# A change to a kernel

A Trainium2 kernel in Tile. Each change is traced through the code before it is run; then its result is given, and at the end why.

## The inputs

From the reference program:

~~~python
D_MODEL = 2048
BATCH = 1
SEQ = 256
DEPTH = 1
D_MIX = D_MODEL
DA_WIDTH = D_MIX // 2
DA_HEADS = 8
DA_HEAD_V = DA_WIDTH // DA_HEADS
DA_HEAD_QK = DA_HEAD_V // 2
GLA_WIDTH = D_MIX - DA_WIDTH
GLA_HEADS = 4
GLA_KEY_DIM = GLA_WIDTH // 2
GLA_HEAD_K = GLA_KEY_DIM // GLA_HEADS
GLA_HEAD_V = GLA_WIDTH // GLA_HEADS
GLA_GATE_RANK = 16
GLA_GATE_NORMALIZER = 16.0
GLA_CHUNK = 64
Q_BLOCK = 128
D_FF = ((8 * D_MODEL // 3 + 255) // 256) * 256
CONV_WIDTH = 3
NORM_EPS = 1e-6
N_MOD = 6
PROJ_SIZES = (DA_WIDTH, DA_WIDTH, DA_WIDTH,
              GLA_KEY_DIM, GLA_KEY_DIM, GLA_WIDTH,
              GLA_WIDTH, GLA_GATE_RANK)
N_PROJ = sum(PROJ_SIZES)
PROJ_SPLITS = tuple(int(s) for s in np.cumsum(PROJ_SIZES)[:-1])
kernel_name = "hybrid_diffattn_gla_convffn_adaln"
_drawn_inputs = setup_inputs
def setup_inputs(seed: int = 0) -> dict:
    key = jax.random.key(seed)
    ks = jax.random.split(key, 20)
    n = jax.random.normal
    f = jnp.float32
    return {
        "x": n(ks[0], (BATCH, SEQ, D_MODEL), f),
        "c": n(ks[1], (BATCH, D_MODEL), f),
        "w_ada": n(ks[2], (DEPTH, D_MODEL, N_MOD * D_MODEL), f) * D_MODEL ** -0.5,
        "b_ada": n(ks[3], (DEPTH, N_MOD * D_MODEL), f) * 0.02,
        "g_mix_norm": 1.0 + 0.02 * n(ks[4], (DEPTH, D_MODEL), f),
        "w_in": n(ks[5], (DEPTH, D_MODEL, N_PROJ), f) * D_MODEL ** -0.5,
        "diff_lambda": 0.1 * n(ks[6], (DEPTH, 4, DA_HEAD_QK), f),
        "g_diff_subln": 1.0 + 0.02 * n(ks[7], (DEPTH, DA_HEAD_V), f),
        "w_gk_up": n(ks[8], (DEPTH, GLA_GATE_RANK, GLA_KEY_DIM), f) * GLA_GATE_RANK ** -0.5,
        "b_gk": 0.02 * n(ks[9], (DEPTH, GLA_KEY_DIM), f),
        "g_gla_norm": 1.0 + 0.02 * n(ks[10], (DEPTH, GLA_HEAD_V), f),
        "w_o": n(ks[11], (DEPTH, D_MIX, D_MODEL), f) * D_MIX ** -0.5,
        "g_ffn_norm": 1.0 + 0.02 * n(ks[12], (DEPTH, D_MODEL), f),
        "w_up": n(ks[13], (DEPTH, D_MODEL, 2 * D_FF), f) * D_MODEL ** -0.5,
        "w_conv": n(ks[14], (DEPTH, CONV_WIDTH, D_FF), f) * CONV_WIDTH ** -0.5,
        "b_conv": 0.02 * n(ks[15], (DEPTH, D_FF), f),
        "w_down": n(ks[16], (DEPTH, D_FF, D_MODEL), f) * D_FF ** -0.5,
        "g_final": 1.0 + 0.02 * n(ks[17], (D_MODEL,), f),
    }
def setup_inputs(seed=0):
    import zlib
    import numpy as np
    out = dict(_drawn_inputs(seed))
    spreads = {}
    factors = {'g_mix_norm': 4.398,
     'g_diff_subln': 62.624,
     'b_gk': 23.42,
     'g_gla_norm': 31.189,
     'g_ffn_norm': 13.275,
     'b_conv': 21.309,
     'g_final': 23.784}
    for name, (base, spread) in spreads.items():
        noise = np.random.default_rng([zlib.crc32(name.encode()), seed]).standard_normal(out[name].shape)
        drawn = base * np.exp(spread * noise) if base else spread * noise
        out[name] = __import__('jax').numpy.asarray(drawn.astype(out[name].dtype))
    for name, factor in factors.items():
        out[name] = (out[name] * factor).astype(out[name].dtype)
    return out
~~~

## The kernel

This version passes the check below.

~~~python
import math
from contextlib import ExitStack
import concourse.bass as bass
from concourse import mybir
from concourse._compat import with_exitstack
F32 = mybir.dt.float32
F32R = mybir.dt.float32r
BF16 = mybir.dt.bfloat16
U8 = mybir.dt.uint8
AF = mybir.ActivationFunctionType
ALU = mybir.AluOpType
AX = mybir.AxisListType
P = 128
T = 256
NTB = T // P
D = 2048
KT = D // P
KGROUPS = (2, 4, 4, 6)
DA_HEADS = 8
GLA_HEADS = 4
D_FF = 5632
NCH = D_FF // 512
FT = D_FF // P
EPS = 1e-6
DA_SCALE = 64 ** -0.5
GLA_SCALE = 128 ** -0.5
LAM_INIT = 0.8 - 0.6 * math.exp(-0.3 * 0)
NLEV = 7
R_LAST, S_GLA, S_DA, R_WO, R_SP, R_UP = 0.4, 3, 5, 0.5, 0.5, 0.15
NSP = 4
C_DQ, C_DK, C_DV, C_GQ, C_GK, C_GV, C_GG, C_LOW = 0, 1024, 2048, 3072, 3584, 4096, 5120, 6144
@with_exitstack
def tile_decoder_layer(
    ctx: ExitStack, tc, x, c, w_ada, b_ada, g_mix_norm, w_in, diff_lambda, g_diff_subln,
    w_gk_up, b_gk, g_gla_norm, w_o, g_ffn_norm, w_up, w_conv, b_conv, w_down, g_final, out,
):
    nc = tc.nc
    PSUM = bass.MemoryType.PSUM
    V, A, G, PE = nc.vector, nc.scalar, nc.gpsimd, nc.tensor
    const = ctx.enter_context(tc.tile_pool(name="const", bufs=1))
    xpool = ctx.enter_context(tc.tile_pool(name="xpool", bufs=1))
    accp = ctx.enter_context(tc.tile_pool(name="accp", bufs=2))
    stage = ctx.enter_context(tc.tile_pool(name="stage", bufs=1))
    ktp = ctx.enter_context(tc.tile_pool(name="ktp", bufs=8))
    RAW, WH, WL = 5, 3, 3
    w_ada_v = w_ada[0].rearrange("(kt p) n -> p kt n", p=P)
    w_in_v = w_in[0].rearrange("(kt p) n -> p kt n", p=P)
    w_o_v = w_o[0].rearrange("(kt p) n -> p kt n", p=P)
    w_up_v = w_up[0].rearrange("(kt p) n -> p kt n", p=P)
    w_down_v = w_down[0].rearrange("(kt p) n -> p kt n", p=P)
    def kt_tile(name):
        return ktp.tile([P, 2, 2, T], F32R, tag="kt", name=name)
    bg, credit, rate = [], [0.0], [0.0]
    def step():
        while bg:
            if next(bg[0][1], "end") != "end":
                return
            bg.pop(0)
    def drain(name):
        while any(n == name for n, _ in bg):
            step()
    def load_unit(view, kt, c0):
        credit[0] += rate[0]
        while credit[0] >= 1.0:
            credit[0] -= 1.0
            step()
        raw = stage.tile([P, 2, 512], F32, tag="raw", name="raw", bufs=RAW)
        nc.sync.dma_start(out=raw, in_=view[:, kt:kt + 2, c0:c0 + 512])
        h = stage.tile([P, 2, 512], F32R, tag="wh", name="wh", bufs=WH)
        l = stage.tile([P, 2, 512], F32R, tag="wl", name="wl", bufs=WL)
        A.activation(h, raw, AF.Copy)
        V.tensor_tensor(l, raw, h, op=ALU.subtract)
        return h, l
    def b_block(ps, view, c0, kts, xt, first, last):
        for kt in kts[::2]:
            h, l = load_unit(view, kt, c0)
            for j in range(2):
                k = kt + j
                for m in range(4):
                    ms = slice(m * P, (m + 1) * P)
                    for i, (w, xx) in enumerate(((h, 0), (h, 1), (l, 0))):
                        PE.matmul(
                            ps[:, m * T:(m + 1) * T], w[:, j, ms], xt[k][:, xx, :],
                            start=(first and k == kts[0] and m % 2 == 0 and i == 0),
                            stop=(last and k == kts[-1] and m % 2 == 1 and i == 2),
                            skip_group_check=True,
                        )
    def a_block(ps, view, c0, kts, xt, first, last, tbs=(0, 1)):
        for kt in kts[::2]:
            h, l = load_unit(view, kt, c0)
            for j in range(2):
                k = kt + j
                for tb in tbs:
                    tsl = slice(tb * P, (tb + 1) * P)
                    for i, (w, xx) in enumerate(((h, 0), (l, 0), (h, 1))):
                        PE.matmul(
                            ps[:, tb * 512:(tb + 1) * 512], xt[k][:, xx, tsl], w[:, j, :],
                            start=(first and k == kts[0] and i == 0),
                            stop=(last and k == kts[-1] and i == 2),
                            skip_group_check=True,
                        )
    ident = const.tile([P, P], F32, name="ident")
    G.memset(ident, 0.0)
    G.affine_select(out=ident, in_=ident, compare_op=ALU.not_equal, fill=1.0, base=0,
                    pattern=[[-1, P]], channel_multiplier=1)
    ones = const.tile([P, P], F32, name="ones")
    V.memset(ones, 1.0)
    EPSN = {P: 0, T: 1, D: 2}
    epsn = const.tile([P, 3], F32, name="epsn")
    for n, i in EPSN.items():
        V.memset(epsn[:, i:i + 1], n * EPS)
    def exp_ln_tables():
        tc.keep_in_program_order(A.preload_act_table_set("natural_log_exp_and_others"))
    def rsqrt_m2(dst, src, n, t):
        A.activation(dst, src, AF.Ln, bias=epsn[:, EPSN[n]:EPSN[n] + 1])
        A.activation(dst, dst, AF.Exp, scale=-0.5)
        V.tensor_tensor(t, dst, dst, op=ALU.mult)
        V.scalar_tensor_tensor(t, src, n * EPS, t, op0=ALU.add, op1=ALU.mult)
        V.scalar_tensor_tensor(dst, t, -3.0, dst, op0=ALU.add, op1=ALU.mult)
    vecs = [c[0], g_mix_norm[0], g_ffn_norm[0]]
    cols = const.tile([P, 3 * KT], F32, name="cols")
    bcol = const.tile([P, 6 * KT], F32, name="bcol")
    nconv = const.tile([P, 4, FT], F32, name="nconv")
    xT = xpool.tile([P, KT, T], F32, name="xT")
    s2 = const.tile([P, KT], F32, name="s2")
    sh2 = const.tile([P, KT], F32, name="sh2")
    gt1 = const.tile([P, KT], F32, name="gt1")
    gt2 = const.tile([P, KT], F32, name="gt2")
    w_ada4 = w_ada_v.rearrange("p kt (s n) -> p kt s n", n=D)
    CK, GM, GF = 0, KT, 2 * KT
    def ada_gen(segs, width, c0, finish, psp):
        n = width * len(segs)
        acc = accp.tile([P, n], F32, tag="acc", name="acc")
        for kt in range(KT):
            raw = stage.tile([P, n], F32, tag="raw", name="raw_a", bufs=RAW)
            if len(segs) > 1:
                nc.sync.dma_start(out=raw.rearrange("p (a b) -> p a b", a=2),
                                  in_=w_ada4[:, kt, segs[0]:segs[1] + 1, c0:c0 + width])
            else:
                nc.sync.dma_start(out=raw, in_=w_ada4[:, kt, segs[0], c0:c0 + width])
            if kt == 0:
                V.tensor_scalar(acc, raw, cols[:, CK:CK + 1], None, op0=ALU.mult)
            else:
                V.scalar_tensor_tensor(acc, raw, cols[:, CK + kt:CK + kt + 1], acc,
                                       op0=ALU.mult, op1=ALU.add)
            yield
        ps = psp().tile([P, 512], F32, tag="ms", name="ps_mod")
        for j in range(n // P):
            PE.matmul(ps[:, j:j + 1], acc[:, j * P:(j + 1) * P], ones[:, 0:1], start=True, stop=True)
        finish(ps)
        yield
    def mod_cols(s_out, sh_out, seg, g_off, k0, n):
        def finish(ps):
            a, b = k0, k0 + n
            V.tensor_tensor(sh_out[:, a:b], ps[:, 0:n], bcol[:, seg * KT + a:seg * KT + b], op=ALU.add)
            V.tensor_tensor(s_out[:, a:b], ps[:, n:2 * n],
                            bcol[:, (seg + 1) * KT + a:(seg + 1) * KT + b], op=ALU.add)
            V.scalar_tensor_tensor(s_out[:, a:b], s_out[:, a:b], 1.0, cols[:, g_off + a:g_off + b],
                                   op0=ALU.add, op1=ALU.mult)
        return finish
    def gate_cols(dst, seg, hf):
        def finish(ps):
            V.tensor_tensor(dst[:, hf * 8:(hf + 1) * 8], ps[:, 0:8],
                            bcol[:, seg * KT + hf * 8:seg * KT + (hf + 1) * 8], op=ALU.add)
        return finish
    def norm_T(tmp, rst, s_col, sh_col, k0, name, gran):
        res = kt_tile(name)
        val = tmp.tile([P, 2, T], F32, tag="xv", name="xv", bufs=2)
        for j in range(0, 2, gran):
            js = slice(j, j + gran)
            V.tensor_tensor(val[:, js], xT[:, k0 + j:k0 + j + gran],
                            rst.unsqueeze(1).to_broadcast([P, gran, T]), op=ALU.mult)
            for i in range(j, j + gran):
                k = k0 + i
                A.activation(val[:, i], val[:, i], AF.Identity, scale=s_col[:, k:k + 1], bias=sh_col[:, k:k + 1])
            A.activation(res[:, 0, js], val[:, js], AF.Copy)
            V.tensor_tensor(res[:, 1, js], val[:, js], res[:, 0, js], op=ALU.subtract)
        return [res[:, :, i] for i in range(2)]
    p1 = ExitStack()
    c1 = p1.enter_context(tc.tile_pool(name="c1", bufs=1))
    prj = p1.enter_context(tc.tile_pool(name="prj", bufs=1))
    t1 = p1.enter_context(tc.tile_pool(name="t1", bufs=1))
    psm = p1.enter_context(tc.tile_pool(name="psm", bufs=2, space=PSUM))
    pss = p1.enter_context(tc.tile_pool(name="pss", bufs=4, space=PSUM))
    tc.keep_in_program_order(A.preload_act_table_set("silu_and_others"))
    colst = t1.tile([3 * KT, P], F32, tag="w4", name="colst", bufs=3)
    bst = t1.tile([6 * KT, P], F32, tag="w4", name="bst", bufs=3)
    for i, v in enumerate(vecs):
        (nc.sync, nc.scalar, nc.scalar)[i].dma_start(
            out=colst[i * KT:(i + 1) * KT], in_=v.rearrange("(r p) -> r p", p=P))
    nc.scalar.dma_start(out=bst, in_=b_ada[0].rearrange("(r p) -> r p", p=P))
    ps = pss.tile([P, 512], F32, tag="ms", name="ps_cols")
    PE.transpose(ps[:, 0:3 * KT], colst, ident[0:3 * KT, 0:3 * KT])
    V.tensor_copy(cols, ps[:, 0:3 * KT])
    A.activation(cols[:, CK:CK + KT], cols[:, CK:CK + KT], AF.Silu)
    exp_ln_tables()
    V.tensor_scalar(cols[:, GM:GM + 2 * KT], cols[:, GM:GM + 2 * KT], -0.5 * math.sqrt(D), None, op0=ALU.mult)
    ps = pss.tile([P, 512], F32, tag="ms", name="ps_bcol")
    PE.transpose(ps[:, 0:6 * KT], bst, ident[0:6 * KT, 0:6 * KT])
    A.activation(bcol, ps[:, 0:6 * KT], AF.Copy)
    xtok = [[ktp.tile([P, D // 2], F32, tag="kt", name=f"xtok{tb}{hf}") for hf in range(2)] for tb in range(NTB)]
    for tb in range(NTB):
        for hf in range(2):
            nc.scalar.dma_start(out=xtok[tb][hf], in_=x[0, tb * P:(tb + 1) * P, hf * 1024:(hf + 1) * 1024])
    rst1 = c1.tile([P, T], F32, name="rst1")
    rst2 = const.tile([P, T], F32, name="rst2")
    ps_r = pss.tile([P, 512], F32, tag="ms", name="ps_r")
    for tb in range(NTB):
        sq = t1.tile([P, D // 2], F32, tag="w4", name="sq", bufs=3)
        sqa = c1.tile([P, 4], F32, name="sqa", bufs=2)
        for hf in range(2):
            tc.keep_in_program_order(
                A.activation(sq, xtok[tb][hf], AF.Square, accum_out=sqa[:, hf:hf + 1]))
        V.tensor_tensor(sqa[:, 0:1], sqa[:, 0:1], sqa[:, 1:2], op=ALU.add)
        rsqrt_m2(sqa[:, 2:3], sqa[:, 0:1], D, sqa[:, 3:4])
        dg = t1.tile([P, P], F32, tag="w4", name="dg", bufs=3)
        V.tensor_scalar(dg, ident, sqa[:, 2:3], None, op0=ALU.mult)
        PE.matmul(ps_r[:, tb * P:(tb + 1) * P], ones, dg, start=True, stop=True)
    A.activation(rst1, ps_r[:, 0:T], AF.Copy)
    for k in range(0, KT, 2):
        ps = pss.tile([P, 512], F32, tag="ms", name="ps_xT")
        for j in range(2):
            for tb in range(NTB):
                PE.transpose(ps[:, j * T + tb * P:j * T + (tb + 1) * P],
                             xtok[tb][k // 8][:, (k % 8 + j) * P:(k % 8 + j + 1) * P], ident)
        A.activation(xT[:, k:k + 2], ps.rearrange("p (a b) -> p a b", b=T), AF.Copy)
    s1 = c1.tile([P, KT], F32, name="s1")
    sh1 = c1.tile([P, KT], F32, name="sh1")
    causal = c1.tile([P, NTB, T], BF16, name="causal")
    wlowh = c1.tile([P, KT, 16], F32R, name="wlowh")
    wlowl = c1.tile([P, KT, 16], F32R, name="wlowl")
    gdiff = c1.tile([P, P], F32, name="gdiff")
    ggla = c1.tile([P, T], F32, name="ggla")
    lam2 = c1.tile([P, 2], F32, name="lam2")
    neglam = c1.tile([P, 1], F32, name="neglam")
    identh = c1.tile([P, DA_HEADS, P], BF16, name="identh")
    cmat = c1.tile([P, NLEV + 2, P], F32R, name="cmat")
    masks = c1.tile([P, NLEV, P], U8, name="masks")
    lowT = c1.tile([32, T], F32, name="lowT")
    def setup_consts():
        dlam = t1.tile([P, 6, 64], F32, tag="w4", name="dlam", bufs=3)
        dl2 = dlam[:, 4:6]
        wlow = t1.tile([P, KT, 16], F32, tag="w4", name="wlow", bufs=3)
        cz = t1.tile([P, NTB, T], F32, tag="w4", name="cz", bufs=3)
        nc.scalar.dma_start(out=wlow, in_=w_in_v[:, :, C_LOW:C_LOW + 16])
        nc.scalar.dma_start(out=gdiff, in_=g_diff_subln[0].partition_broadcast(P))
        nc.scalar.dma_start(out=ggla, in_=g_gla_norm[0].partition_broadcast(P))
        nc.scalar.dma_start(out=dlam[:, 0:4], in_=diff_lambda[0].partition_broadcast(P))
        A.activation(wlowh, wlow, AF.Copy)
        V.tensor_tensor(wlowl, wlow, wlowh, op=ALU.subtract)
        V.tensor_scalar(gdiff, gdiff, -0.5 * (1.0 - LAM_INIT) * math.sqrt(P), None, op0=ALU.mult)
        V.tensor_scalar(ggla, ggla, -0.5 * GLA_SCALE * math.sqrt(T), None, op0=ALU.mult)
        G.memset(lowT, 1.0)
        V.tensor_tensor(dl2, dlam[:, 0:4:2], dlam[:, 1:4:2], op=ALU.mult)
        V.tensor_reduce(lam2, dl2, axis=AX.X, op=ALU.add)
        A.activation(lam2, lam2, AF.Exp)
        V.tensor_tensor(neglam, lam2[:, 1:2], lam2[:, 0:1], op=ALU.subtract)
        V.tensor_scalar(neglam, neglam, -LAM_INIT, None, op0=ALU.add)
        for tb in range(NTB):
            G.iota(cz[:, tb], pattern=[[1, T]], base=-tb * P, channel_multiplier=-1,
                   allow_small_or_imprecise_dtypes=True)
            G.affine_select(out=cz[:, tb], in_=cz[:, tb], compare_op=ALU.is_ge, fill=-1e30,
                            base=tb * P, pattern=[[-1, T]], channel_multiplier=1)
        V.tensor_copy(causal, cz)
        for h in range(DA_HEADS):
            V.tensor_scalar(identh[:, h], ident, 2.0 ** -(h + 1) / DA_SCALE, None, op0=ALU.mult)
        for l in range(NLEV + 2):
            cf = t1.tile([P, P], F32, tag="w4", name="cf", bufs=3)
            G.memset(cf, 1.0)
            if l < NLEV:
                h = 1 << l
                nb = P // (2 * h)
                v = cf.rearrange("p (n two h) -> p n two h", two=2, h=h)
                f, s = v[:, :, 0, :], v[:, :, 1, :]
                G.affine_select(out=s, in_=s, compare_op=ALU.is_ge, fill=0.0, base=h,
                                pattern=[[2 * h, nb], [1, h]], channel_multiplier=-1)
                G.affine_select(out=s, in_=s, compare_op=ALU.is_ge, fill=0.0, base=-h,
                                pattern=[[-2 * h, nb], [0, h]], channel_multiplier=1)
                G.affine_select(out=f, in_=f, compare_op=ALU.is_ge, fill=0.0, base=-1,
                                pattern=[[-2 * h, nb], [-1, h]], channel_multiplier=1)
                G.affine_select(out=f, in_=f, compare_op=ALU.is_ge, fill=0.0, base=h - 1,
                                pattern=[[2 * h, nb], [0, h]], channel_multiplier=-1)
            elif l == NLEV:
                G.affine_select(out=cf, in_=cf, compare_op=ALU.is_ge, fill=0.0, base=-1,
                                pattern=[[-1, P]], channel_multiplier=1)
            else:
                G.affine_select(out=cf, in_=cf, compare_op=ALU.is_ge, fill=0.0, base=0,
                                pattern=[[1, P]], channel_multiplier=-1)
            V.tensor_copy(cmat[:, l], cf)
        for l in range(NLEV):
            h = 1 << l
            nb = P // (2 * h)
            mf = t1.tile([P, P], F32, tag="w4", name="mf", bufs=3)
            G.memset(mf, 0.0)
            s = mf.rearrange("p (n two h) -> p n two h", two=2, h=h)[:, :, 1, :]
            G.memset(s, 1.0)
            G.affine_select(out=s, in_=s, compare_op=ALU.is_ge, fill=0.0, base=0,
                            pattern=[[-2 * h, nb], [0, h]], channel_multiplier=1)
            G.affine_select(out=s, in_=s, compare_op=ALU.is_ge, fill=0.0, base=h - 1,
                            pattern=[[2 * h, nb], [0, h]], channel_multiplier=-1)
            V.tensor_copy(masks[:, l], mf)
    BLOCKS = [
        ("gk", C_GK, True), ("gq", C_GQ, True), ("gv0", C_GV, False), ("gv1", C_GV + 512, False),
        ("gg0", C_GG, False), ("gg1", C_GG + 512, False),
        ("dq0", C_DQ, True), ("dk0", C_DK, True), ("dv0", C_DV, False),
        ("dq1", C_DQ + 512, True), ("dk1", C_DK + 512, True), ("dv1", C_DV + 512, False),
    ]
    pj = {n: prj.tile([P, 1024], F32, name=f"pj_{n}") for n, _, _ in BLOCKS}
    def silu_gates():
        for hp in range(2):
            A.activation(pj[f"gg{hp}"], pj[f"gg{hp}"], AF.Silu)
        exp_ln_tables()
        for hp in range(2):
            gv = pj[f"gg{hp}"].rearrange("p (a b) -> p a b", b=T)
            V.tensor_tensor(gv, gv, ggla.unsqueeze(1).to_broadcast([P, 4, T]), op=ALU.mult)
    lsh = c1.tile([P, NTB, 512], F32R, name="lsh")
    lsl = c1.tile([P, NTB, 512], F32R, name="lsl")
    def log_decay():
        wgk = t1.tile([32, 512], F32, tag="w4", name="wgk", bufs=3)
        G.memset(wgk, 0.0)
        nc.scalar.dma_start(out=wgk[0:16], in_=w_gk_up[0])
        nc.scalar.dma_start(out=wgk[16:17], in_=b_gk[0:1, :])
        for tb in range(NTB):
            ps = pss.tile([P, 512], F32, tag="ms", name="ps_z")
            PE.matmul(ps, lowT[:, tb * P:(tb + 1) * P], wgk, start=True, stop=True)
            e = t1.tile([P, 512], F32, tag="w4", name="lse", bufs=3)
            m = t1.tile([P, 512], F32, tag="w4", name="lsm", bufs=3)
            A.activation(e, ps, AF.Abs)
            V.tensor_scalar(m, ps, 0.0, None, op0=ALU.min)
            A.activation(e, e, AF.Exp, scale=-1.0)
            A.activation(e, e, AF.Ln, bias=1.0)
            V.tensor_tensor(m, m, e, op=ALU.subtract)
            A.activation(lsh[:, tb], m, AF.Copy)
            V.tensor_tensor(lsl[:, tb], m, lsh[:, tb], op=ALU.subtract)
    def finish_T(ps, dst, xi):
        n = ps.shape[1] // T
        pv = ps.rearrange("p (n t) -> p n t", t=T)
        A.activation(dst[:, 0, xi:xi + n], pv, AF.Copy)
        V.tensor_tensor(dst[:, 1, xi:xi + n], pv, dst[:, 0, xi:xi + n], op=ALU.subtract)
    def gla_a(hd):
        hp, hh = hd // 2, hd % 2
        if hd % 2 == 0:
            W = [t1.tile([P, 4, NTB, P], F32, tag=f"W{i}", name=f"W{i}") for i in range(2)]
        else:
            W = [ktp.tile([P, 4, NTB, P], F32, tag="kt", name=f"Wk{i}") for i in range(2)]
        hsl = slice(hd * P, (hd + 1) * P)
        for tb in range(NTB):
            for half in range(2):
                ps = pss.tile([P, 512], F32, tag="ms", name="ps_e")
                if half == 0:
                    parts = [(ps, cmat[:, 0:4])]
                else:
                    parts = [(ps[:, 0:384], cmat[:, 4:7]), (ps[:, 384:512], cmat[:, 7 + tb])]
                for pi, (po, cm) in enumerate(parts):
                    PE.matmul(po, lsh[:, tb, hsl], cm, start=(pi == 0), stop=False, skip_group_check=True)
                    PE.matmul(po, lsl[:, tb, hsl], cm, start=False, stop=(pi == len(parts) - 1),
                              skip_group_check=True)
                A.activation(W[half][:, :, tb], ps.rearrange("p (a b) -> p a b", b=P), AF.Exp, scale=1.0 / 16.0)
        qv = pj["gq"][:, hd * T:(hd + 1) * T]
        kv = pj["gk"][:, hd * T:(hd + 1) * T]
        for l in range(NLEV):
            h = 1 << l
            wl_ = W[l // 4][:, l % 4].rearrange("p a (n two h) -> p a n two h", two=2, h=h)
            for s, src in ((0, kv), (1, qv)):
                sv = src.rearrange("p (a n two h) -> p a n two h", a=2, two=2, h=h)
                V.tensor_tensor(wl_[:, :, :, s], wl_[:, :, :, s], sv[:, :, :, s], op=ALU.mult)
        for tb, src in ((0, kv), (1, qv)):
            V.tensor_tensor(W[1][:, 3, tb], W[1][:, 3, tb], src[:, tb * P:(tb + 1) * P], op=ALU.mult)
        return W
    def gla_b(hd, W, dst):
        hp, hh = hd // 2, hd % 2
        qv = pj["gq"][:, hd * T:(hd + 1) * T]
        kv = pj["gk"][:, hd * T:(hd + 1) * T]
        at = t1.tile([P, 3, P], F32, tag="at", name="at", bufs=2)
        for tb in range(NTB):
            ts_ = slice(tb * P, (tb + 1) * P)
            pa = pss.tile([P, 512], F32, tag="ms", name="ps_a")
            pb = pss.tile([P, 512], F32, tag="ms", name="ps_b")
            PE.matmul(pa[:, 0:P], kv[:, ts_], qv[:, ts_], start=True, stop=True)
            V.tensor_tensor(at[:, tb], pa[:, 0:P], ident, op=ALU.mult)
            for l in range(NLEV):
                pp = (pa if l < 3 else pb)[:, ((l + 1) % 4) * P:((l + 1) % 4 + 1) * P]
                PE.matmul(pp, W[l // 4][:, l % 4, tb], W[l // 4][:, l % 4, tb], start=True, stop=True)
                V.copy_predicated(at[:, tb], masks[:, l], pp)
        pc = pss.tile([P, 512], F32, tag="ms", name="ps_c")
        PE.matmul(pc[:, 0:P], W[1][:, 3, 0], W[1][:, 3, 1], start=True, stop=True)
        A.activation(at[:, 2], pc[:, 0:P], AF.Copy)
        po = pss.tile([P, 512], F32, tag="ms", name="ps_o")
        vt = pj[f"gv{hp}"]
        v0, v1 = (vt[:, tb * 512 + hh * T:tb * 512 + (hh + 1) * T] for tb in range(2))
        PE.matmul(po[:, 0:T], at[:, 0], v0, start=True, stop=True, skip_group_check=True)
        PE.matmul(po[:, T:2 * T], at[:, 2], v0, start=False, stop=False, skip_group_check=True)
        PE.matmul(po[:, T:2 * T], at[:, 1], v1, start=False, stop=True, skip_group_check=True)
        o = t1.tile([P, NTB, T], F32, tag="og", name="og", bufs=1)
        ss, rr, rt = (t1.tile([P, NTB], F32, tag=f"ogs{i}", name=f"ogs{i}", bufs=2) for i in range(3))
        sq = t1.tile([P, T], F32, tag="ogq", name="ogq", bufs=1)
        for tb in range(NTB):
            A.activation(sq, po[:, tb * T:(tb + 1) * T], AF.Square, scale=GLA_SCALE, accum_out=ss[:, tb:tb + 1])
        rsqrt_m2(rr, ss, T, rt)
        gt = pj[f"gg{hp}"]
        for tb in range(NTB):
            V.scalar_tensor_tensor(o[:, tb], po[:, tb * T:(tb + 1) * T], rr[:, tb:tb + 1],
                                   gt[:, tb * 512 + hh * T:tb * 512 + (hh + 1) * T],
                                   op0=ALU.mult, op1=ALU.mult)
        pt = pss.tile([P, 512], F32, tag="ms", name="ps_t")
        for i in range(2):
            for tb in range(NTB):
                PE.transpose(pt[:, i * T + tb * P:i * T + (tb + 1) * P], o[:, tb, i * P:(i + 1) * P], ident)
        finish_T(pt, dst, 0)
    def da_a(h):
        b, hb = h // 4, h % 4
        q, k = pj[f"dq{b}"], pj[f"dk{b}"]
        st = t1.tile([P, NTB, 8], F32, tag="st", name="st", bufs=3)
        pt = prj.tile([P, NTB, 2, T], F32, tag=("pj_gv0", "pj_gv1")[h % 2], name="pt")
        ps = [pss.tile([P, 512], F32, tag="ms", name=f"ps_s{m}") for m in range(2)]
        for m in range(2):
            rs = slice(m * 64, (m + 1) * 64)
            for tb in range(NTB):
                n = (tb + 1) * P
                pv = ps[m][:, tb * P:tb * P + n]
                PE.matmul(pv, identh[:, h], causal[:, tb, 0:n], start=(tb == 0), stop=False,
                          skip_group_check=True)
                PE.matmul(pv, q[rs, hb * T + tb * P:hb * T + (tb + 1) * P],
                          k[rs, hb * T:hb * T + n], start=False, stop=(tb == 1), skip_group_check=True)
            for tb in range(NTB):
                n = (tb + 1) * P
                V.tensor_reduce(st[:, tb, m:m + 1], ps[m][:, tb * P:tb * P + n], axis=AX.X, op=ALU.max)
            V.tensor_scalar(st[:, :, m:m + 1], st[:, :, m:m + 1], -DA_SCALE, None, op0=ALU.mult)
            for tb in range(NTB):
                n = (tb + 1) * P
                A.activation(pt[:, tb, m, 0:n], ps[m][:, tb * P:tb * P + n], AF.Exp, scale=DA_SCALE,
                             bias=st[:, tb, m:m + 1], accum_out=st[:, tb, 2 + m:3 + m])
        return st, pt
    def da_b(h, st, ptile, dst):
        b, hb = h // 4, h % 4
        v = pj[f"dv{b}"]
        pd_ps = pss.tile([P, 512], F32, tag="ms", name="ps_pd")
        V.reciprocal(st[:, :, 4:6], st[:, :, 2:4])
        V.scalar_tensor_tensor(st[:, :, 6:7], st[:, :, 5:6], neglam[:, 0:1], st[:, :, 2:3],
                               op0=ALU.mult, op1=ALU.mult)
        for tb in range(NTB):
            n = (tb + 1) * P
            V.scalar_tensor_tensor(ptile[:, tb, 0, 0:n], ptile[:, tb, 1, 0:n], st[:, tb, 6:7],
                                   ptile[:, tb, 0, 0:n], op0=ALU.mult, op1=ALU.add)
        for i, (tb, kb) in enumerate(((0, 0), (1, 0), (1, 1))):
            PE.transpose(pd_ps[:, i * P:(i + 1) * P], ptile[:, tb, 0, kb * P:(kb + 1) * P], ident)
        pdT = t1.tile([P, 3, P], F32, tag="at", name="pdT", bufs=2)
        A.activation(pdT, pd_ps[:, 0:384].rearrange("p (a b) -> p a b", b=P), AF.Copy)
        po = pss.tile([P, 512], F32, tag="ms", name="ps_od")
        v0, v1 = (v[:, tb * 512 + hb * P:tb * 512 + (hb + 1) * P] for tb in range(2))
        PE.matmul(po[:, 0:P], pdT[:, 0], v0, start=True, stop=True, skip_group_check=True)
        PE.matmul(po[:, P:2 * P], pdT[:, 1], v0, start=False, stop=False, skip_group_check=True)
        PE.matmul(po[:, P:2 * P], pdT[:, 2], v1, start=False, stop=True, skip_group_check=True)
        o = t1.tile([P, NTB, P], F32, tag="od", name="od", bufs=2)
        sq = t1.tile([P, P], F32, tag="odq", name="odq", bufs=1)
        ss, rr, rt = (t1.tile([P, NTB], F32, tag=f"ods{i}", name=f"ods{i}", bufs=2) for i in range(3))
        for tb in range(NTB):
            A.activation(sq, po[:, tb * P:(tb + 1) * P], AF.Square, scale=st[:, tb, 4:5],
                         accum_out=ss[:, tb:tb + 1])
        rsqrt_m2(rr, ss, P, rt)
        V.tensor_tensor(rr, rr, st[:, :, 4], op=ALU.mult)
        for tb in range(NTB):
            V.scalar_tensor_tensor(o[:, tb], po[:, tb * P:(tb + 1) * P], rr[:, tb:tb + 1], gdiff,
                                   op0=ALU.mult, op1=ALU.mult)
        pt = pss.tile([P, 512], F32, tag="ms", name="ps_ot")
        for tb in range(NTB):
            PE.transpose(pt[:, tb * P:(tb + 1) * P], o[:, tb], ident)
        finish_T(pt[:, 0:T], dst, hb % 2)
    psp = [pss]
    def get_ps():
        return psp[0]
    KG = [list(range(sum(KGROUPS[:g]), sum(KGROUPS[:g + 1]))) for g in range(len(KGROUPS))]
    for g, kts in enumerate(KG):
        for k0, n in [(k, min(4, kts[-1] + 1 - k)) for k in kts[::4]]:
            bg.append((f"ada1_{g}", ada_gen((0, 1), n * P, k0 * P, mod_cols(s1, sh1, 0, GM, k0, n), get_ps)))
    for hf in range(2):
        bg.append(("gt1", ada_gen((2,), 1024, hf * 1024, gate_cols(gt1, 2, hf), get_ps)))
    for g in range(4):
        bg.append((f"ada2_{g}", ada_gen((3, 4), 512, g * 512, mod_cols(s2, sh2, 3, GF, 4 * g, 4), get_ps)))
    for hf in range(2):
        bg.append(("gt2", ada_gen((5,), 1024, hf * 1024, gate_cols(gt2, 5, hf), get_ps)))
    def n_steps(name):
        return 17 * sum(n == name for n, _ in bg)
    def steps(n):
        for _ in range(n):
            step()
    mixT = [None] * (KT // 2)
    def gla():
        todo = None
        for hd in range(GLA_HEADS + 1):
            W = gla_a(hd) if hd < GLA_HEADS else None
            if todo:
                mixT[4 + todo[0]] = kt_tile(f"mixT{4 + todo[0]}")
                gla_b(*todo, mixT[4 + todo[0]])
            todo = (hd, W)
            steps(S_GLA)
    def da(b):
        todo = None
        for h in list(range(4 * b, 4 * b + 4)) + [None]:
            got = da_a(h) if h is not None else None
            if todo:
                ph = todo[0]
                if ph % 2 == 0:
                    mixT[ph // 2] = kt_tile(f"mixT{ph // 2}")
                da_b(*todo, mixT[ph // 2])
            todo = (h, *got) if got else None
            steps(S_DA)
    setup_consts()
    drain("ada1_0")
    hT = norm_T(t1, rst1, s1, sh1, 0, "hT0", 1)
    for g, kts in enumerate(KG):
        last = g == len(KG) - 1
        rate[0] = R_LAST if last else n_steps(f"ada1_{g + 1}") / (5.0 * len(kts)) + 0.01
        for bi, (n, c0, tr) in enumerate(BLOCKS):
            if not last and bi == 10:
                rate[0] = 0.0
                drain(f"ada1_{g + 1}")
                for k in KG[g + 1][::2]:
                    hT += norm_T(t1, rst1, s1, sh1, k, f"hT{k}", 2)
            ps = psm.tile([P, 1024], F32, tag="mm", name="ps_mm")
            (b_block if tr else a_block)(ps, w_in_v, c0, kts, hT, True, True)
            if g == 0:
                A.activation(pj[n], ps, AF.Copy)
            else:
                V.tensor_tensor(pj[n], ps, pj[n], op=ALU.add)
            if bi == 0:
                ps = pss.tile([P, 512], F32, tag="ms", name="ps_low")
                for k in kts:
                    for i, (w, xx) in enumerate(((wlowh, 0), (wlowh, 1), (wlowl, 0))):
                        PE.matmul(ps[0:16, 0:T], w[:, k, :], hT[k][:, xx, :],
                                  start=(k == kts[0] and i == 0), stop=(k == kts[-1] and i == 2))
                if g == 0:
                    A.activation(lowT[0:16], ps[0:16, 0:T], AF.Copy)
                else:
                    V.tensor_tensor(lowT[0:16], ps[0:16, 0:T], lowT[0:16], op=ALU.add)
                if last:
                    log_decay()
            if last and n == "gg1":
                silu_gates()
                gla()
            if last and n[:2] == "dv":
                da(int(n[2]))
    drain("gt1")
    KO = list(range(8, 16)) + list(range(0, 8))
    ps_q = pss.tile([P, 512], F32, tag="ms", name="ps_q")
    mix = [mixT[k // 2][:, :, k % 2] for k in range(KT)]
    def wo_part(nb, ps, a, b):
        b_block(ps, w_o_v, nb * 512, KO[a:b], mix, a == 0, b == KT)
        if b < KT:
            return
        for m in range(4):
            k = nb * 4 + m
            V.scalar_tensor_tensor(xT[:, k], ps[:, m * T:(m + 1) * T], gt1[:, k:k + 1], xT[:, k],
                                   op0=ALU.mult, op1=ALU.add)
            sq = t1.tile([P, T], F32, tag="ogq", name="sq2", bufs=1)
            A.activation(sq, xT[:, k], AF.Square)
            PE.matmul(ps_q[:, 0:T], ones, sq, start=(k == 0), stop=(k == KT - 1))
    rate[0] = R_WO
    po = [psm.tile([P, 1024], F32, tag="mm", name="ps_o") for _ in range(2)]
    for a, b in ((0, 12), (12, 16)):
        for nb in range(2):
            wo_part(nb, po[nb], a, b)
    for nb in range(2, 4):
        wo_part(nb, psm.tile([P, 1024], F32, tag="mm", name="ps_o"), 0, KT)
    rate[0] = 0.0
    drain("ada2_1")
    rt2 = t1.tile([P, T], F32, tag="ogq", name="rt2", bufs=1)
    rsqrt_m2(rst2, ps_q[:, 0:T], D, rt2)
    h2T = []
    for k in range(0, 8, 2):
        h2T += norm_T(t1, rst2, s2, sh2, k, f"h2T{k}", 1 if k == 0 else 2)
    for j in range(4):
        cst = t1.tile([FT, P], F32, tag="w4", name="cst", bufs=3)
        src = w_conv[0, j] if j < 3 else b_conv[0]
        nc.scalar.dma_start(out=cst, in_=src.rearrange("(r p) -> r p", p=P))
        ps = pss.tile([P, 512], F32, tag="ms", name="ps_cv")
        PE.transpose(ps[:, 0:FT], cst, ident[0:FT, 0:FT])
        A.activation(nconv[:, j], ps[:, 0:FT], AF.Copy)
    p1.close()
    actp = ctx.enter_context(tc.tile_pool(name="actp", bufs=1))
    t2 = ctx.enter_context(tc.tile_pool(name="t2", bufs=1))
    psm = ctx.enter_context(tc.tile_pool(name="psm2", bufs=3, space=PSUM))
    pss = ctx.enter_context(tc.tile_pool(name="pss2", bufs=2, space=PSUM))
    psp[0] = pss
    K0, K1 = list(range(8)), list(range(8, KT))
    spill = []
    rate[0] = R_SP
    for ch in range(NSP):
        sp = actp.tile([P, 2, 1024], F32, tag=f"act{ch}", name=f"spill{ch}")
        for i, base in enumerate((D_FF, 0)):
            ps = psm.tile([P, 1024], F32, tag="mm", name="ps_h")
            b_block(ps, w_up_v, base + ch * 512, K0, h2T, True, True)
            A.activation(sp[:, i], ps, AF.Copy)
        spill.append(sp)
    rate[0] = 0.0
    drain("ada2_3")
    for k in range(8, KT, 2):
        h2T += norm_T(t2, rst2, s2, sh2, k, f"h2T{k}", 2)
    act = []
    rate[0] = R_UP
    for ch in range(NCH):
        part = ch < NSP
        kts = K1 if part else K0 + K1
        psg = psm.tile([P, 1024], F32, tag="mm", name="ps_g")
        b_block(psg, w_up_v, D_FF + ch * 512, kts, h2T, True, True)
        if part:
            V.tensor_tensor(spill[ch][:, 0], psg, spill[ch][:, 0], op=ALU.add)
        gv = (spill[ch][:, 0] if part else psg).rearrange("p (m t) -> p m t", t=T)
        y = t2.tile([P, 4, T], F32, tag="w4", name="y", bufs=3)
        for m in range(4):
            f = ch * 4 + m
            A.activation(y[:, m], gv[:, m], AF.Identity, scale=nconv[:, 2, f:f + 1], bias=nconv[:, 3, f:f + 1])
            for s in (1, 2):
                V.scalar_tensor_tensor(y[:, m, s:T], gv[:, m, 0:T - s], nconv[:, 2 - s, f:f + 1], y[:, m, s:T],
                                       op0=ALU.mult, op1=ALU.add)
        A.activation(y, y, AF.Gelu)
        psu = psm.tile([P, 1024], F32, tag="mm", name="ps_u")
        b_block(psu, w_up_v, ch * 512, kts, h2T, True, True)
        if part:
            V.tensor_tensor(spill[ch][:, 1], psu, spill[ch][:, 1], op=ALU.add)
        uv = spill[ch][:, 1] if part else psu
        V.tensor_tensor(y, uv.rearrange("p (m t) -> p m t", t=T), y, op=ALU.mult)
        a = actp.tile([P, 2, 4, T], F32R, tag=f"act{ch}", name=f"act{ch}")
        A.activation(a[:, 0], y, AF.Copy)
        V.tensor_tensor(a[:, 1], y, a[:, 0], op=ALU.subtract)
        act += [a[:, :, m] for m in range(4)]
    gfin = [ktp.tile([P, D // 2], F32, tag="kt", name=f"gfin{hf}") for hf in range(2)]
    for hf in range(2):
        nc.scalar.dma_start(out=gfin[hf], in_=g_final[hf * 1024:(hf + 1) * 1024].partition_broadcast(P))
        A.activation(gfin[hf], gfin[hf], AF.Copy, scale=-0.5 * math.sqrt(D))
    z = [[ktp.tile([P, D // 2], F32, tag="kt", name=f"z{tb}{hf}") for hf in range(2)] for tb in range(NTB)]
    exp_ln_tables()
    ssq3 = const.tile([P, NTB, 4], F32, name="ssq3")
    ss3, rst3, rt3 = (const.tile([P, NTB], F32, name=n) for n in ("ss3", "rst3", "rt3"))
    KD = list(range(FT))
    for nb in range(4):
        ps = psm.tile([P, 1024], F32, tag="mm", name="ps_d")
        b_block(ps, w_down_v, nb * 512, KD, act, True, True)
        if nb == 0:
            rate[0] = 0.0
            drain("gt2")
        csl = slice(nb % 2 * 512, (nb % 2 + 1) * 512)
        for m in range(4):
            k = nb * 4 + m
            V.scalar_tensor_tensor(xT[:, k], ps[:, m * T:(m + 1) * T], gt2[:, k:k + 1], xT[:, k],
                                   op0=ALU.mult, op1=ALU.add)
        for tb in range(NTB):
            pt = pss.tile([P, 512], F32, tag="ms", name="ps_y")
            for m in range(4):
                PE.transpose(pt[:, m * P:(m + 1) * P], xT[:, nb * 4 + m, tb * P:(tb + 1) * P], ident)
            sq = t2.tile([P, 512], F32, tag="xv", name="sq3", bufs=2)
            A.activation(sq, pt, AF.Square, accum_out=ssq3[:, tb, nb:nb + 1])
            V.tensor_tensor(z[tb][nb // 2][:, csl], pt, gfin[nb // 2][:, csl], op=ALU.mult)
    for tb in range(NTB):
        V.tensor_reduce(ss3[:, tb:tb + 1], ssq3[:, tb], axis=AX.X, op=ALU.add)
        rsqrt_m2(rst3[:, tb:tb + 1], ss3[:, tb:tb + 1], D, rt3[:, tb:tb + 1])
        for hf in range(2):
            hs = slice(hf * 1024, (hf + 1) * 1024)
            zz = z[tb][hf]
            if hf == 0:
                V.tensor_scalar(zz, zz, rst3[:, tb:tb + 1], None, op0=ALU.mult)
            else:
                A.activation(zz, zz, AF.Copy, scale=rst3[:, tb:tb + 1])
            (nc.sync, nc.scalar)[hf].dma_start(out=out[0, tb * P:(tb + 1) * P, hs], in_=zz)
_INS = ['x', 'c', 'w_ada', 'b_ada', 'g_mix_norm', 'w_in', 'diff_lambda', 'g_diff_subln', 'w_gk_up', 'b_gk',
        'g_gla_norm', 'w_o', 'g_ffn_norm', 'w_up', 'w_conv', 'b_conv', 'w_down', 'g_final']
_OUTS = [((1, 256, 2048), 'float32')]
def kernel(**inputs):
    import numpy as _np
    import concourse.bacc as _bacc
    import concourse.tile as _tile
    from concourse import mybir as _mybir
    from concourse.bass_utils import run_bass_kernel_spmd as _run
    nc = _bacc.Bacc("TRN2", target_bir_lowering=False, num_devices=1)
    arrays, args = {}, []
    for name in _INS:
        a = _np.ascontiguousarray(inputs[name])
        arrays[f"in_{name}_dram"] = a
        args.append(nc.dram_tensor(f"in_{name}_dram", a.shape, _mybir.dt.from_np(a.dtype), kind="ExternalInput").ap())
    for i, (shape, dtype) in enumerate(_OUTS):
        dt = _mybir.dt.from_np(_np.dtype(dtype))
        args.append(nc.dram_tensor(f"out_{i}_dram", shape, dt, kind="ExternalOutput").ap())
    with _tile.TileContext(nc) as tc:
        tile_decoder_layer(tc, *args)
    r = _run(nc, [arrays], core_ids=[0])
    got = tuple(r.results[0][f"out_{i}_dram"] for i in range(len(_OUTS)))
    return got[0]
~~~

## The check

Each version is built for the chip and then run in the instruction-level simulator with its race detector on. The run must end, and the outputs must be finite and agree with the reference within bounds. A version can fail by a data race, a semaphore race, a deadlock, NaN or inf, wrong values, a read of memory that it has not written, or a refusal by the build. The simulator fills memory that was never written with NaN and refuses most reads of bytes that still belong to an earlier tile. Tile gives a tile its slot at its first write; tiles of one tag take their slots in the order in which the code first writes them, while other ready work may be reordered; a deadlock over slots is found when the kernel is built.

## Change 1, to the kernel above

~~~diff
--- before.py
+++ after.py
@@ -15,7 +15,7 @@
 NTB = T // P
 D = 2048
 KT = D // P
-KGROUPS = (2, 4, 4, 6)
+KGROUPS = (4, 6, 6)
 DA_HEADS = 8
 GLA_HEADS = 4
 D_FF = 5632
@@ -26,8 +26,9 @@
 GLA_SCALE = 128 ** -0.5
 LAM_INIT = 0.8 - 0.6 * math.exp(-0.3 * 0)
 NLEV = 7
-R_LAST, S_GLA, S_DA, R_WO, R_SP, R_UP = 0.4, 3, 5, 0.5, 0.5, 0.15
+R_LAST, S_GLA, S_DA, R_LATER, R_WO, R_SP, R_UP = 0.4, 3, 3, 0.4, 0.5, 0.5, 0.15
 NSP = 4
+PE_ADA = ()
 C_DQ, C_DK, C_DV, C_GQ, C_GK, C_GV, C_GG, C_LOW = 0, 1024, 2048, 3072, 3584, 4096, 5120, 6144
 @with_exitstack
 def tile_decoder_layer(
@@ -128,6 +129,33 @@
     gt2 = const.tile([P, KT], F32, name="gt2")
     w_ada4 = w_ada_v.rearrange("p kt (s n) -> p kt s n", n=D)
     CK, GM, GF = 0, KT, 2 * KT
+    sel = const.tile([P, 1], F32, name="sel")
+    V.memset(sel, 0.0)
+    for j in range(4):
+        V.memset(sel[32 * j:32 * j + 1], 1.0)
+    def ada_pe(segs, width, c0, finish, psp):
+        n = width * len(segs)
+        half = n // 2
+        ps = [psp().tile([P, 512], F32, tag="ms", name="ps_ada") for _ in range(2)]
+        for kt in range(KT):
+            raw = stage.tile([P, n], F32, tag="raw", name="raw_a", bufs=RAW)
+            nc.sync.dma_start(out=raw.rearrange("p (a b) -> p a b", a=2),
+                              in_=w_ada4[:, kt, segs[0]:segs[1] + 1, c0:c0 + width])
+            j = kt % 4
+            for i in range(2):
+                PE.matmul(ps[i][32 * j:32 * j + 32, 0:half],
+                          cols[:, CK + kt:CK + kt + 1].to_broadcast([P, 32]),
+                          raw[:, i * half:(i + 1) * half], start=(kt < 4), stop=(kt >= KT - 4),
+                          tile_position=(0, 32 * j), skip_group_check=True)
+            yield
+        acc = accp.tile([P, n], F32, tag="acc", name="acc_p")
+        for i in range(2):
+            A.activation(acc[:, i * half:(i + 1) * half], ps[i][:, 0:half], AF.Copy)
+        pc = psp().tile([P, 512], F32, tag="ms", name="ps_mod")
+        for j in range(n // P):
+            PE.matmul(pc[:, j:j + 1], acc[:, j * P:(j + 1) * P], sel, start=True, stop=True)
+        finish(pc)
+        yield
     def ada_gen(segs, width, c0, finish, psp):
         n = width * len(segs)
         acc = accp.tile([P, n], F32, tag="acc", name="acc")
@@ -303,8 +331,8 @@
         ("gk", C_GK, True), ("gq", C_GQ, True), ("gv0", C_GV, False), ("gv1", C_GV + 512, False),
         ("gg0", C_GG, False), ("gg1", C_GG + 512, False),
         ("dq0", C_DQ, True), ("dk0", C_DK, True), ("dv0", C_DV, False),
-        ("dq1", C_DQ + 512, True), ("dk1", C_DK + 512, True), ("dv1", C_DV + 512, False),
     ]
+    LATER = [("dq1", C_DQ + 512, True), ("dk1", C_DK + 512, True), ("dv1", C_DV + 512, False)]
     pj = {n: prj.tile([P, 1024], F32, name=f"pj_{n}") for n, _, _ in BLOCKS}
     def silu_gates():
         for hp in range(2):
@@ -339,10 +367,10 @@
         V.tensor_tensor(dst[:, 1, xi:xi + n], pv, dst[:, 0, xi:xi + n], op=ALU.subtract)
     def gla_a(hd):
         hp, hh = hd // 2, hd % 2
-        if hd % 2 == 0:
+        if hd != 1:
             W = [t1.tile([P, 4, NTB, P], F32, tag=f"W{i}", name=f"W{i}") for i in range(2)]
         else:
-            W = [ktp.tile([P, 4, NTB, P], F32, tag="kt", name=f"Wk{i}") for i in range(2)]
+            W = [prj.tile([P, 4, NTB, P], F32, tag=f"pj_{n}", name=f"W_{n}") for n in ("dk1", "dv1")]
         hsl = slice(hd * P, (hd + 1) * P)
         for tb in range(NTB):
             for half in range(2):
@@ -367,21 +395,27 @@
         for tb, src in ((0, kv), (1, qv)):
             V.tensor_tensor(W[1][:, 3, tb], W[1][:, 3, tb], src[:, tb * P:(tb + 1) * P], op=ALU.mult)
         return W
-    def gla_b(hd, W, dst):
+    def gla_b(hd, W):
         hp, hh = hd // 2, hd % 2
         qv = pj["gq"][:, hd * T:(hd + 1) * T]
         kv = pj["gk"][:, hd * T:(hd + 1) * T]
         at = t1.tile([P, 3, P], F32, tag="at", name="at", bufs=2)
-        for tb in range(NTB):
-            ts_ = slice(tb * P, (tb + 1) * P)
-            pa = pss.tile([P, 512], F32, tag="ms", name="ps_a")
-            pb = pss.tile([P, 512], F32, tag="ms", name="ps_b")
-            PE.matmul(pa[:, 0:P], kv[:, ts_], qv[:, ts_], start=True, stop=True)
-            V.tensor_tensor(at[:, tb], pa[:, 0:P], ident, op=ALU.mult)
-            for l in range(NLEV):
-                pp = (pa if l < 3 else pb)[:, ((l + 1) % 4) * P:((l + 1) % 4 + 1) * P]
-                PE.matmul(pp, W[l // 4][:, l % 4, tb], W[l // 4][:, l % 4, tb], start=True, stop=True)
-                V.copy_predicated(at[:, tb], masks[:, l], pp)
+        a01 = at[:, 0:2]
+        for e in range(0, NLEV + 1, 2):
+            ps = pss.tile([P, 512], F32, tag="ms", name="ps_a")
+            pv = ps.rearrange("p (e t n) -> p e t n", e=2, t=NTB)
+            for i in range(2):
+                for tb in range(NTB):
+                    if e + i == 0:
+                        lhs, rhs = kv[:, tb * P:(tb + 1) * P], qv[:, tb * P:(tb + 1) * P]
+                    else:
+                        lhs = rhs = W[(e + i - 1) // 4][:, (e + i - 1) % 4, tb]
+                    PE.matmul(pv[:, i, tb], lhs, rhs, start=True, stop=True)
+            for i in range(2):
+                if e + i == 0:
+                    V.tensor_tensor(a01, pv[:, 0], ident.unsqueeze(1).to_broadcast([P, NTB, P]), op=ALU.mult)
+                else:
+                    V.copy_predicated(a01, masks[:, e + i - 1].unsqueeze(1).to_broadcast([P, NTB, P]), pv[:, i])
         pc = pss.tile([P, 512], F32, tag="ms", name="ps_c")
         PE.matmul(pc[:, 0:P], W[1][:, 3, 0], W[1][:, 3, 1], start=True, stop=True)
         A.activation(at[:, 2], pc[:, 0:P], AF.Copy)
@@ -391,7 +425,6 @@
         PE.matmul(po[:, 0:T], at[:, 0], v0, start=True, stop=True, skip_group_check=True)
         PE.matmul(po[:, T:2 * T], at[:, 2], v0, start=False, stop=False, skip_group_check=True)
         PE.matmul(po[:, T:2 * T], at[:, 1], v1, start=False, stop=True, skip_group_check=True)
-        o = t1.tile([P, NTB, T], F32, tag="og", name="og", bufs=1)
         ss, rr, rt = (t1.tile([P, NTB], F32, tag=f"ogs{i}", name=f"ogs{i}", bufs=2) for i in range(3))
         sq = t1.tile([P, T], F32, tag="ogq", name="ogq", bufs=1)
         for tb in range(NTB):
@@ -399,14 +432,18 @@
         rsqrt_m2(rr, ss, T, rt)
         gt = pj[f"gg{hp}"]
         for tb in range(NTB):
-            V.scalar_tensor_tensor(o[:, tb], po[:, tb * T:(tb + 1) * T], rr[:, tb:tb + 1],
-                                   gt[:, tb * 512 + hh * T:tb * 512 + (hh + 1) * T],
+            gsl = gt[:, tb * 512 + hh * T:tb * 512 + (hh + 1) * T]
+            V.scalar_tensor_tensor(gsl, po[:, tb * T:(tb + 1) * T], rr[:, tb:tb + 1], gsl,
                                    op0=ALU.mult, op1=ALU.mult)
+    def gla_T(hd):
+        hp, hh = hd // 2, hd % 2
+        mixT[4 + hd] = kt_tile(f"mixT{4 + hd}")
         pt = pss.tile([P, 512], F32, tag="ms", name="ps_t")
         for i in range(2):
             for tb in range(NTB):
-                PE.transpose(pt[:, i * T + tb * P:i * T + (tb + 1) * P], o[:, tb, i * P:(i + 1) * P], ident)
-        finish_T(pt, dst, 0)
+                c0 = tb * 512 + hh * T + i * P
+                PE.transpose(pt[:, i * T + tb * P:i * T + (tb + 1) * P], pj[f"gg{hp}"][:, c0:c0 + P], ident)
+        finish_T(pt, mixT[4 + hd], 0)
     def da_a(h):
         b, hb = h // 4, h % 4
         q, k = pj[f"dq{b}"], pj[f"dk{b}"]
@@ -431,7 +468,7 @@
                 A.activation(pt[:, tb, m, 0:n], ps[m][:, tb * P:tb * P + n], AF.Exp, scale=DA_SCALE,
                              bias=st[:, tb, m:m + 1], accum_out=st[:, tb, 2 + m:3 + m])
         return st, pt
-    def da_b(h, st, ptile, dst):
+    def da_b(h, st, ptile):
         b, hb = h // 4, h % 4
         v = pj[f"dv{b}"]
         pd_ps = pss.tile([P, 512], F32, tag="ms", name="ps_pd")
@@ -451,7 +488,7 @@
         PE.matmul(po[:, 0:P], pdT[:, 0], v0, start=True, stop=True, skip_group_check=True)
         PE.matmul(po[:, P:2 * P], pdT[:, 1], v0, start=False, stop=False, skip_group_check=True)
         PE.matmul(po[:, P:2 * P], pdT[:, 2], v1, start=False, stop=True, skip_group_check=True)
-        o = t1.tile([P, NTB, P], F32, tag="od", name="od", bufs=2)
+        o = pj[f"dq{b}"][:, hb * T:(hb + 1) * T].rearrange("p (t n) -> p t n", t=NTB)
         sq = t1.tile([P, P], F32, tag="odq", name="odq", bufs=1)
         ss, rr, rt = (t1.tile([P, NTB], F32, tag=f"ods{i}", name=f"ods{i}", bufs=2) for i in range(3))
         for tb in range(NTB):
@@ -462,17 +499,22 @@
         for tb in range(NTB):
             V.scalar_tensor_tensor(o[:, tb], po[:, tb * P:(tb + 1) * P], rr[:, tb:tb + 1], gdiff,
                                    op0=ALU.mult, op1=ALU.mult)
+    def da_T(hp):
+        b, hb = hp // 2, hp % 2 * 2
+        mixT[hp] = kt_tile(f"mixT{hp}")
         pt = pss.tile([P, 512], F32, tag="ms", name="ps_ot")
-        for tb in range(NTB):
-            PE.transpose(pt[:, tb * P:(tb + 1) * P], o[:, tb], ident)
-        finish_T(pt[:, 0:T], dst, hb % 2)
+        for i in range(2):
+            for tb in range(NTB):
+                c0 = (hb + i) * T + tb * P
+                PE.transpose(pt[:, i * T + tb * P:i * T + (tb + 1) * P], pj[f"dq{b}"][:, c0:c0 + P], ident)
+        finish_T(pt, mixT[hp], 0)
     psp = [pss]
     def get_ps():
         return psp[0]
     KG = [list(range(sum(KGROUPS[:g]), sum(KGROUPS[:g + 1]))) for g in range(len(KGROUPS))]
     for g, kts in enumerate(KG):
         for k0, n in [(k, min(4, kts[-1] + 1 - k)) for k in kts[::4]]:
-            bg.append((f"ada1_{g}", ada_gen((0, 1), n * P, k0 * P, mod_cols(s1, sh1, 0, GM, k0, n), get_ps)))
+            bg.append((f"ada1_{g}", (ada_pe if g in PE_ADA else ada_gen)((0, 1), n * P, k0 * P, mod_cols(s1, sh1, 0, GM, k0, n), get_ps)))
     for hf in range(2):
         bg.append(("gt1", ada_gen((2,), 1024, hf * 1024, gate_cols(gt1, 2, hf), get_ps)))
     for g in range(4):
@@ -490,8 +532,7 @@
         for hd in range(GLA_HEADS + 1):
             W = gla_a(hd) if hd < GLA_HEADS else None
             if todo:
-                mixT[4 + todo[0]] = kt_tile(f"mixT{4 + todo[0]}")
-                gla_b(*todo, mixT[4 + todo[0]])
+                gla_b(*todo)
             todo = (hd, W)
             steps(S_GLA)
     def da(b):
@@ -499,20 +540,21 @@
         for h in list(range(4 * b, 4 * b + 4)) + [None]:
             got = da_a(h) if h is not None else None
             if todo:
-                ph = todo[0]
-                if ph % 2 == 0:
-                    mixT[ph // 2] = kt_tile(f"mixT{ph // 2}")
-                da_b(*todo, mixT[ph // 2])
+                da_b(*todo)
+                if b and todo[0] % 2:
+                    da_T(todo[0] // 2)
             todo = (h, *got) if got else None
             steps(S_DA)
     setup_consts()
     drain("ada1_0")
-    hT = norm_T(t1, rst1, s1, sh1, 0, "hT0", 1)
+    hT = []
+    for k in KG[0][::2]:
+        hT += norm_T(t1, rst1, s1, sh1, k, f"hT{k}", 1 if k == 0 else 2)
     for g, kts in enumerate(KG):
         last = g == len(KG) - 1
-        rate[0] = R_LAST if last else n_steps(f"ada1_{g + 1}") / (5.0 * len(kts)) + 0.01
+        rate[0] = R_LAST if last else n_steps(f"ada1_{g + 1}") / (4.0 * len(kts)) + 0.01
         for bi, (n, c0, tr) in enumerate(BLOCKS):
-            if not last and bi == 10:
+            if not last and bi == 8:
                 rate[0] = 0.0
                 drain(f"ada1_{g + 1}")
                 for k in KG[g + 1][::2]:
@@ -538,8 +580,19 @@
             if last and n == "gg1":
                 silu_gates()
                 gla()
-            if last and n[:2] == "dv":
-                da(int(n[2]))
+            if last and n == "dv0":
+                da(0)
+    rate[0] = R_LATER
+    for n, c0, tr in LATER:
+        pj[n] = prj.tile([P, 1024], F32, tag=f"pj_{n}", name=f"pj_{n}")
+        ps = psm.tile([P, 1024], F32, tag="mm", name="ps_mm")
+        (b_block if tr else a_block)(ps, w_in_v, c0, list(range(KT)), hT, True, True)
+        A.activation(pj[n], ps, AF.Copy)
+    da(1)
+    for hd in range(GLA_HEADS):
+        gla_T(hd)
+    for hp in range(2):
+        da_T(hp)
     drain("gt1")
     KO = list(range(8, 16)) + list(range(0, 8))
     ps_q = pss.tile([P, 512], F32, tag="ms", name="ps_q")
~~~

### Trace

1. Hunks in the diff's order.
 - Constants: `KGROUPS = (4, 6, 6)`, `S_DA` 3, new `R_LATER`, and `PE_ADA = ()`.
 - New const tile `sel` (4 bytes per partition) and a new generator `ada_pe`.
 - `BLOCKS` loses dq1, dk1 and dv1, which move to `LATER`.
 - `gla_a`: the W pair comes from t1 tags W0/W1 when `hd != 1`, and from prj tags pj_dk1/pj_dv1 when hd is 1.
 - `gla_b`: score tiles go from two per token block to four per head, with both token blocks in one PSUM tile; `o` is dropped and the result is written in place into `pj["gg.."]`.
 - `gla_T` is new: transposes and `finish_T` into a kt tile.
 - `da_b`: `o` now lives in the head's slice of `pj["dq.."]`. `da_T` is new.
 - The bg list selects `ada_pe` or `ada_gen`.
 - `gla` and `da` change their calls; the `hT` start covers four k-tiles; the norm point moves to `bi == 8`.
 - After the group loop come the LATER projections, `da(1)`, `gla_T` and `da_T`.

2. `ada_pe`. `g in PE_ADA` is false for 0, 1 and 2, so the generator is never created. `sel` is written by five memsets at starts 0, 0, 32, 64 and 96, and nothing reads it. No effect on values.

3. KGROUPS. 4+6+6 = 16, so KG is 0..3, 4..9, 10..15. For a six-group, `kts[::4]` gives k0 = 4 with n = 4 and k0 = 8 with n = 2; widths are 512 and 256, and the raw tiles are 1024 and 512 floats. Both fit the raw tag's largest size. `mod_cols` with n = 2 reads `ps[:, 0:2]` and `ps[:, 2:4]`, and `n // P` inside `ada_gen` is 512/128 = 4 columns. Consistent. The drains of ada1_1 and ada1_2 come before the norm that reads s1/sh1.

4. kt slots, 8 of 4096 bytes. The four xtok tiles go first and are released by the xT transposes. hT takes 2, then 3, then 3, which is 8 by the last group. Does anything ask for a ninth while hT is live? `gla_a` no longer touches ktp. `da(0)` has b = 0, so `if b and todo[0] % 2` skips `da_T`. LATER is the last reader of hT; then `da(1)` asks for mixT2 and mixT3, followed by mixT4..7 and mixT0..1, eight in all. This closes, because no LATER instruction depends on a mixT tile.

5. prj tags. The head-1 W pair takes pj_dk1 and pj_dv1. The LATER dk1/dv1 tiles are first written after the program point of `gla_b(1)`, which is the last reader of that pair. dq1 has its own tag. The pt tiles in `da_a` use pj_gv0/pj_gv1, whose last readers are in `gla_b`, before `da(0)`. No conflict in order.

6. In-place outputs. `gsl` is both input and output of one `scalar_tensor_tensor` with identical addresses, and each head owns its own 256-column part per token block. `gla_T` reads `tb * 512 + hh * T + i * P`, which matches that layout. In `da_b`, `o` covers columns hb*256..hb*256+255 of dq; q of that head was read in `da_a(h)`, and `da_a(h+1)` reads the next slice. `da_T(2)` gives b = 1, hb = 0, heads 4 and 5, both done when `todo[0]` is 5. Layout closes.

7. `gla_b` scores. For e = 0, 2, 4, 6 each tile holds [2, 2, 128] = 512 floats, one bank. Each matmul is a one-shot into its own columns with `start=True`; clearing the bits of the bank does no harm since nothing accumulates there. W index for e+i = 1..7 is level 0..6, the same levels as before. The predicate is a broadcast of the U8 mask over two token blocks. Only one PSUM input is used per Vector instruction. Values hold.

8. W slots in t1. `t1` is opened with `bufs=1` and the W tiles carry no override, so tags W0 and W1 have one slot each. The loop in `gla` runs `W = gla_a(hd)` before `gla_b(*todo)`:
 - hd 0: W of head 0 in t1; no todo.
 - hd 1: W of head 1 in prj; then `gla_b(0)` reads the t1 pair.
 - hd 2: W of head 2 in t1, after `gla_b(0)`, so the slot can be free; then `gla_b(1)`.
 - hd 3: `hd != 1` holds, so W of head 3 asks for t1 W0 again, while head 2's pair is still unread; `gla_b(2)` comes after.
 Before the change, head 3 used ktp and did not meet this.

9. Can the scheduler get out by running `gla_b(2)` first? The rule lets other ready work move ahead, so the resources of `gla_b(2)` decide. `gla_a(3)` creates a `ps_e` tile for each of tb 0, 1 and half 0, 1: four tiles of tag ms in `pss`, which has `bufs=4`. Each is released only by `A.activation(W[half][:, :, tb], ps...)`. For half 0 that first write of W0 needs the slot held by head 2.
 `gla_b(2)` starts with `ps = pss.tile(..., tag="ms", name="ps_a")`. Tiles of one tag are first written in code order, so ps_a comes after all four ps_e tiles and needs one of them released. None can be: the half-0 pair waits on slot W0 and the half-1 pair on slot W1.

10. Is some release of head 2's pair independent of ms? W0's levels 0..3 are read as matmul operands into ps_a tiles, and W1's levels 4..6 likewise; `W[1][:, 3]` is read into ps_c, also tag ms and later still. So every last reader of head 2 lies behind ps_a. The cycle is: ps_a waits for a ps_e slot, ps_e waits for the exp into W of head 3, that waits for head 2's W, and that waits for ps_a. Background `ps_mod` tiles use the same tag and add no slots.

11. Weighing. Steps 2 to 7 leave no wrong value, uncovered read or illegal operand on the printed lines; og and od are removed, so space shrinks. The cycle in steps 8 to 10 holds under every allowed order, since one W slot, four ms slots and code order within a tag fix it. The forecast is a deadlock over slots, found as the kernel is built.

Verdict before the run: it deadlocks (chance of passing: 4 in 100).

### Result

The version deadlocked.

~~~text
DeadlockException: Deadlock detected!
Tile cst_5353 (needed by I-5354, InstDMACopy from kernel.py::628) is waiting for a slot of tag 'w4' of pool 't1' (bufs=3); all of that tag's slots are held by cst_5338, cst_5343, cst_5348.
Tile W0_2575 (needed by I-2580, InstActivation from kernel.py::386) is waiting for a slot of tag 'W0' (without tag= or offset=, a tile's tag is its name) of pool 't1' (bufs=1); all of that tag's slots are held by W0_2472.
Tile W1_2576 (needed by I-2586, InstActivation from kernel.py::386) is waiting for a slot of tag 'W1' (without tag= or offset=, a tile's tag is its name) of pool 't1' (bufs=1); all of that tag's slots are held by W1_2473.
Tile ps_a_2614 (needed by I-2615, InstMatmult from kernel.py::413) is waiting for a slot of tag 'ms' of pool 'pss' (bufs=4); all of that tag's slots are held by ps_e_2577, ps_e_2581, ps_e_2587, ps_e_2591.
Tile acc_3926 (needed by I-3929, InstTensorScalarPtr from kernel.py::170) is waiting for a slot of tag 'acc' (without tag= or offset=, a tile's tag is its name) of pool 'accp' (bufs=2); all of that tag's slots are held by acc_2662, acc_3132.
Tile raw_a_3992 (needed by I-3993, InstDMACopy from kernel.py::165) is waiting for a slot of tag 'raw' of pool 'stage' (bufs=5); all of that tag's slots are held by raw_a_3927, raw_a_3930, raw_a_3933, raw_a_3986, raw_a_3989.
If the tiles on a line above must be live at the same time, raise bufs= for their tag or give some of them another tag.
  line 736, in kernel: with _tile.TileContext(nc) as tc:
~~~

## Trying a fix

Steps 8 to 10 found this fault: W0_2575 and W1_2576 wait for W0_2472 and W1_2473, while ps_a_2614 waits behind the four ps_e tiles. The `hd != 1` test must stop sending head 3 to t1; pj_dk1 and pj_dv1 are free after `gla_b(1)`.

~~~diff
--- before.py
+++ after.py
@@ -368,5 +368,5 @@
     def gla_a(hd):
         hp, hh = hd // 2, hd % 2
-        if hd != 1:
+        if hd % 2 == 0:
             W = [t1.tile([P, 4, NTB, P], F32, tag=f"W{i}", name=f"W{i}") for i in range(2)]
         else:
~~~

Head 3's pair now reuses the prj slots of head 1, whose last readers in `gla_b(1)` precede `gla_a(3)`; head 2 keeps the t1 pair. The LATER dk1 and dv1 tiles follow `gla_b(3)`. Both tags already hold 1024 floats, so the space total stays. The cst, acc and raw lines look like followers of the ms cycle. The main risk is a second fault hidden behind the build, such as the broadcast mask or the kt order; both recount well. Chance of passing: 88 in 100.

The patched version passed the check.

The run confirms that the patched version builds and passes the check, so no second fault lay behind the slot cycle there; it was not run on a chip. The patch cures the fault for the check. It gives up head 3's use of the `t1` pair: `gla_a(3)` now waits for the readers in `gla_b(1)`, and the later dk1 and dv1 tiles wait for those in `gla_b(3)`. More slots for W0 and W1 would be another place to mend, if the space allows.

## Why change 1 failed

The deciding rule is given with the check: tiles of one tag are first written in the order in which the code writes them. So `gla_b(2)` cannot take an 'ms' slot ahead of `gla_a(3)`, although its work is ready. Before the change `hd % 2 == 0` alternated the pools, and head 3 took its pair from `ktp`, so no pair was requested again before its last readers had been passed in the code.

On a chip. The build stops while the instructions are being ordered, so no program exists and nothing reaches a chip.

The trace in hindsight. The forecast was right, and steps 8 to 10 decided it. The trace named no second fault, and the run of the patched version showed none. That version keeps the six-group modulation, the in-place `gsl` and `o`, and the two-block score tiles, so the doubts closed in steps 3 to 7 stay closed for the check.

To carry over. When a change re-keys which pool a loop's double-held tiles come from, list the slot of each trip beside the trip that last reads it, and check whether that reader needs another tag whose slots the waiting producer already fills, or whose earlier tiles that producer has yet to write.
